# A change to a kernel

A Trainium2 kernel in Tile. Each change is traced through the code before it is run; then its result is given, and at the end why.

## The inputs

From the reference program:

~~~python
D_MODEL = 1024
BATCH = 1
SEQ = 512
DEPTH = 1
N_HEADS = 8
HEAD_DIM = 128
GDN_WIDTH = N_HEADS * HEAD_DIM
SC_WIDTH = D_MODEL
CONV_W = 3
CHUNK = 64
D_FF = 4 * D_MODEL
LN_EPS = 1e-5
RMS_EPS = 1e-6
L2_EPS = 1e-6
DEEPNORM_ALPHA = (2 * DEPTH) ** 0.25
DEEPNORM_BETA = (8 * DEPTH) ** -0.25
IN_SPLITS = (3 * GDN_WIDTH,
             GDN_WIDTH,
             2 * N_HEADS,
             2 * N_HEADS,
             SC_WIDTH,
             SC_WIDTH,
             SC_WIDTH,
             D_MODEL,
             D_MODEL)
IN_COLS = sum(IN_SPLITS)
kernel_name = 'hybrid_gdn_shortconv_deepnorm_encoder'
_drawn_inputs = setup_inputs
def setup_inputs(seed: int = 0) -> dict:
    key = jax.random.key(seed)
    ks = jax.random.split(key, 20)
    f32 = jnp.float32
    nrm = lambda k, shape, s: jax.random.normal(k, shape, f32) * s
    x = jax.random.normal(ks[0], (BATCH, SEQ, D_MODEL), f32)
    w_in = nrm(ks[1], (DEPTH, D_MODEL, IN_COLS), D_MODEL ** -0.5)
    conv_qkv = nrm(ks[2], (DEPTH, CONV_W, 3 * GDN_WIDTH), CONV_W ** -0.5)
    a_log = jnp.log(jax.random.uniform(ks[3], (DEPTH, 2, N_HEADS), f32, 1.0, 16.0))
    dt = jnp.exp(jax.random.uniform(ks[4], (DEPTH, 2, N_HEADS), f32,
                                    math_log(1e-3), math_log(1e-1)))
    dt_bias = dt + jnp.log(-jnp.expm1(-dt))
    gdn_norm_w = 1.0 + nrm(ks[5], (DEPTH, HEAD_DIM), 0.02)
    w_o_gdn = nrm(ks[6], (DEPTH, GDN_WIDTH, D_MODEL), GDN_WIDTH ** -0.5)
    conv_sc = nrm(ks[7], (DEPTH, CONV_W, SC_WIDTH), CONV_W ** -0.5)
    w_o_sc = nrm(ks[8], (DEPTH, SC_WIDTH, D_MODEL), SC_WIDTH ** -0.5)
    w_out = nrm(ks[9], (DEPTH, D_MODEL, D_MODEL), DEEPNORM_BETA * D_MODEL ** -0.5)
    ln1_g = 1.0 + nrm(ks[10], (DEPTH, D_MODEL), 0.02)
    ln1_b = nrm(ks[11], (DEPTH, D_MODEL), 0.02)
    w_up = nrm(ks[12], (DEPTH, D_MODEL, D_FF), D_MODEL ** -0.5)
    b_up = nrm(ks[13], (DEPTH, D_FF), 0.02)
    w_down = nrm(ks[14], (DEPTH, D_FF, D_MODEL), DEEPNORM_BETA * D_FF ** -0.5)
    b_down = nrm(ks[15], (DEPTH, D_MODEL), 0.02)
    ln2_g = 1.0 + nrm(ks[16], (DEPTH, D_MODEL), 0.02)
    ln2_b = nrm(ks[17], (DEPTH, D_MODEL), 0.02)
    return {'x': x, 'w_in': w_in, 'conv_qkv': conv_qkv, 'a_log': a_log, 'dt_bias': dt_bias,
            'gdn_norm_w': gdn_norm_w, 'w_o_gdn': w_o_gdn, 'conv_sc': conv_sc, 'w_o_sc': w_o_sc,
            'w_out': w_out, 'ln1_g': ln1_g, 'ln1_b': ln1_b, 'w_up': w_up, 'b_up': b_up,
            'w_down': w_down, 'b_down': b_down, 'ln2_g': ln2_g, 'ln2_b': ln2_b}
def setup_inputs(seed=0):
    import zlib
    import numpy as np
    out = dict(_drawn_inputs(seed))
    spreads = {}
    factors = {'gdn_norm_w': 22.599,
     'ln1_g': 2.792,
     'ln1_b': 2.751,
     'b_up': 4.773,
     'b_down': 18.726,
     'ln2_g': 8.122,
     'ln2_b': 8.191}
    for name, (base, spread) in spreads.items():
        noise = np.random.default_rng([zlib.crc32(name.encode()), seed]).standard_normal(out[name].shape)
        drawn = base * np.exp(spread * noise) if base else spread * noise
        out[name] = jnp.asarray(drawn.astype(out[name].dtype))
    for name, factor in factors.items():
        out[name] = (out[name] * factor).astype(out[name].dtype)
    return out
~~~

## The kernel

This version passes the check below. Parts that the changes do not touch are left out, as marked.

~~~python
# ... lines 1 to 4 stand in the diff
from concourse.masks import make_identity
from concourse._compat import with_exitstack
F32 = mybir.dt.float32
F32R = mybir.dt.float32r
I32 = mybir.dt.int32
AF = mybir.ActivationFunctionType
ALU = mybir.AluOpType
AX = mybir.AxisListType
P = 128
NT = 512
D = 1024
KT = D // P
NH = 8
NCH = 4
DFF = 4096
KF = DFF // P
TT = NT // P
ALPHA = 2.0 ** 0.25
# ... lines 23 to 28 stand in the diff
    ctx: ExitStack,
    tc: tile.TileContext,
    xT: bass.AP,
    x: bass.AP,
    w_in: bass.AP,
    w_ab: bass.AP,
    cw_qkv: bass.AP,
# ... lines 36 to 50 left out
    diag: bass.AP,
    out: bass.AP,
):
    nc = tc.nc
    act = nc.scalar.activation
    tt = nc.vector.tensor_tensor
    stt = nc.vector.scalar_tensor_tensor
    cons = ctx.enter_context(tc.tile_pool(name="cons", bufs=1))
    wpool = ctx.enter_context(tc.tile_pool(name="wpool", bufs=2))
    slab = ctx.enter_context(tc.tile_pool(name="slab", bufs=1))
    psum = ctx.enter_context(tc.tile_pool(name="psum", bufs=1, space=bass.MemoryType.PSUM))
    dram = ctx.enter_context(tc.tile_pool(name="dram", bufs=1, space=bass.MemoryType.DRAM))
    def ps(kind, name, shape=(P, NT)):
        return psum.tile(list(shape), F32, tag=kind, name=name, bufs={"m": 2, "g": 2, "l": 1, "s": 2, "o": 1}[kind])
# ... lines 65 to 87 stand in the diff
    wab = gnear.tile([P, KT, 32], F32, tag="lx", name="wab", bufs=2)
    wabs = gnear.tile([P, KT, 64], F32R, tag="dec", name="wabs", bufs=1)
    ones = cons.tile([P, P], F32, name="ones")
    nc.vector.memset(ones, 1.0)
    warm = ps("l", "warm")
    for i in range(10):
        nc.tensor.matmul(warm[:, :P], ones, ones, start=True, stop=True)
    first = {}
    def load_first(blk, half):
        if half == 0:
            first[blk] = (wpool.tile([P, KT * P], F32, tag="raw", name=f"raw_in{blk}", bufs=3),
                          *(wpool.tile([P, KT * P], F32R, tag=t, name=f"{t}_in{blk}") for t in ("wh", "wl")))
        c = slice(half * 4 * P, (half + 1) * 4 * P)
        raw, wh, wl = (t[:, c] for t in first[blk])
        nc.sync.dma_start(out=raw, in_=w_in[blk][:, c])
        split(wh, wl, raw)
    nc.sync.dma_start(out=wab, in_=w_ab)
    split(wabs[:, :, :32], wabs[:, :, 32:], wab)
    for k in range(KT):
        xr = slab.tile([P, NT], F32, tag="C", name=f"xr{k}", bufs=8)
        nc.sync.dma_start(out=xr, in_=xT[k])
        split(xh[k], xl[k], xr, nc.gpsimd if k == 3 else None)
        if k in FIRST:
            load_first(*FIRST[k])
    ident = cons.tile([P, P], F32, name="ident")
    make_identity(nc, ident)
    tri, madd = [], []
    for d in range(2):
        t = cons.tile([P, P], F32, name=f"tri{d}")
        m = cons.tile([P, P], F32, name=f"madd{d}")
        sg = 1 if d == 0 else -1
        nc.gpsimd.affine_select(out=t, in_=ones, pattern=[[sg, P]], compare_op=ALU.is_ge,
                                fill=0.0, base=0, channel_multiplier=-sg)
        nc.gpsimd.memset(m, 0.0)
        nc.gpsimd.affine_select(out=m, in_=m, pattern=[[sg, P]], compare_op=ALU.is_ge,
# ... lines 123 to 132 stand in the diff
    nc.sync.dma_start(out=cws, in_=cw_sc)
    alog = cons.tile([P, 16], F32, name="alog")
    nc.sync.dma_start(out=alog, in_=a_log.partition_broadcast(P))
    dtb = cons.tile([P, 16], F32, name="dtb")
    nc.sync.dma_start(out=dtb, in_=dt_bias.partition_broadcast(P))
    nw = cons.tile([P, 1], F32, name="nw")
    nc.sync.dma_start(out=nw, in_=norm_w)
    nwn = cons.tile([P, 1], F32, name="nwn")
    nc.vector.tensor_scalar(out=nwn, in0=nw, scalar1=-(128.0 ** 0.5), scalar2=None, op0=ALU.mult)
    bup = cons.tile([P, KF], F32, name="bup")
    nc.sync.dma_start(out=bup, in_=b_up)
    epsl = cons.tile([P, 1], F32, name="epsl")
    nc.vector.memset(epsl, LN_EPS)
# ... lines 146 to 151 stand in the diff
        for o, wk, xk in parts if k == 0 else parts[::-1]:
            nc.tensor.matmul(o, wk, xk, start=(k == 0 and xk is xh[0]), stop=(k == KT - 1 and xk is xh[k]))
    abT = gnear.tile([64, NT], F32, tag="lx", name="abT", bufs=2)
    nc.vector.tensor_copy(out=abT, in_=pab[:64])
    id2 = cons.tile([64, 32], F32, name="id2")
    for i in range(2):
        nc.vector.tensor_copy(out=id2[32 * i:32 * i + 32], in_=ident[32 * i:32 * i + 32, 32 * i:32 * i + 32])
    pabt = ps("g", "pabt")
    for c in range(NCH):
        nc.tensor.matmul(pabt[:, c * 32:(c + 1) * 32], abT[:, c * P:(c + 1) * P], id2, start=True, stop=True)
    ab = cons.tile([P, NCH, 32], F32, name="ab")
    nc.vector.tensor_copy(out=ab, in_=pabt[:, :NCH * 32].rearrange("p (c j) -> p c j", j=32))
    def sm(name, shape=(P, NCH, 16)):
        return cons.tile(list(shape), F32, name=name)
    scr = gnear.tile([P, 8, NCH, 16], F32, tag="dec", name="scr", bufs=1)
    av = scr[:, 0]
    tt(out=av, in0=ab[:, :, 0:16], in1=dtb.unsqueeze(1).broadcast_to([P, NCH, 16]), op=ALU.add)
    ea = sm("ea", (P, 16))
    act(out=ea, in_=alog, func=AF.Exp)
# ... lines 171 to 177 stand in the diff
    zz = scr[:, 4]
    tt(out=zz, in0=ex, in1=den, op=ALU.mult)
    z2 = scr[:, 5]
    tt(out=z2, in0=zz, in1=zz, op=ALU.mult)
    pl = scr[:, 6]
    nc.vector.tensor_scalar(out=pl, in0=z2, scalar1=2.0 / 17.0, scalar2=2.0 / 15.0, op0=ALU.mult, op1=ALU.add)
    tt(out=pl, in0=pl, in1=z2, op=ALU.mult)
    for j in (13, 11, 9, 7, 5, 3):
        stt(out=pl, in0=pl, scalar=2.0 / j, in1=z2, op0=ALU.add, op1=ALU.mult)
    stt(out=pl, in0=pl, scalar=2.0, in1=zz, op0=ALU.add, op1=ALU.mult)
    stt(out=pl, in0=av, scalar=0.0, in1=pl, op0=ALU.max, op1=ALU.add)
    gg = sm("gg", (P, 2, NCH, 8))
    for d in range(2):
        stt(out=gg[:, d], in0=pl[:, :, 8 * d:8 * d + 8], scalar=-1.0,
            in1=ea[:, 8 * d:8 * d + 8].unsqueeze(1).broadcast_to([P, NCH, 8]), op0=ALU.mult, op1=ALU.mult)
    be = sm("be", (P, 2, NCH, 8))
    for d in range(2):
        act(out=be[:, d], in_=ab[:, :, 16 + 8 * d:24 + 8 * d], func=AF.Exp, scale=-1.0)
    nc.vector.tensor_scalar(out=be, in0=be, scalar1=1.0, scalar2=None, op0=ALU.add)
    nc.vector.reciprocal(out=be, in_=be)
    nc.vector.tensor_scalar(out=be, in0=be, scalar1=-1.0, scalar2=None, op0=ALU.mult)
    pgc = ps("g", "pgc")
# ... lines 200 to 203 left out
    gc = sm("gc", (P, 2, NCH, 8))
    gcf = gc.rearrange("p d c h -> p (d c h)")
    nc.vector.tensor_copy(out=gcf, in_=pgc[:, 0:64])
    egc = sm("egc", (P, 2, NCH, 8))
    act(out=egc.rearrange("p d c h -> p (d c h)"), in_=gcf, func=AF.Exp)
    egl = sm("egl", (P, 2, NCH, 8))
    act(out=egl.rearrange("p d c h -> p (d c h)"), in_=pgc[:, 64:128], func=AF.Exp)
    ekd = sm("ekd", (P, 2, NCH, 8))
    ekdf = ekd.rearrange("p d c h -> p (d c h)")
    tt(out=ekdf, in0=pgc[:, 64:128], in1=gcf, op=ALU.subtract)
    act(out=ekdf, in_=ekdf, func=AF.Exp)
    pgt = ps("g", "pgt")
    nc.tensor.transpose(pgt[:64, :P], gcf, ident)
    gct = sm("gct", (64, P))
# ... lines 218 to 273 stand in the diff
        nc.vector.tensor_reduce(out=sq4, in_=q2t.rearrange("p (c b f) -> p b c f", b=4, f=32), axis=AX.X, op=ALU.add)
        sqd = dram.tile([4, 32, 4, NCH], F32, tag="sqd", name=f"sqd{h}", bufs=2)
        nc.sync.dma_start(out=sqd.rearrange("a t b c -> (a t) b c"), in_=sq4)
# ... lines 277 to 309 stand in the diff
                cs = slice(c * P, (c + 1) * P)
# ... lines 311 to 374 stand in the diff
            for c in range(NCH):
                for a in range(nq):
                    o = a ^ 1
# ... lines 378 to 383 stand in the diff
                for a in range(nq):
                    o = a ^ 1
                    nc.tensor.matmul(pyv[sl[a], c, :], x_[sl[o], c, :], N[sl[o], a % 2, c, sl[o]], start=True, stop=True)
            for a in range(nq):
                o = a ^ 1
                if a % 2 == 0:
                    nc.vector.tensor_copy(out=N[sl[a], 0, :, sl[o]], in_=pyv[sl[a]])
                else:
                    act(out=N[sl[a], 1, :, sl[o]], in_=pyv[sl[a]], func=AF.Copy)
        def inv32(a, c):
# ... lines 394 to 437 stand in the diff
    def gdn_end(h, ss, ot):
        so = gdn.tile([P, NCH], F32, tag="so", name=f"so{h}", bufs=2)
# ... lines 440 to 471 stand in the diff
        h = late.tile([P, KT, NT], F32R, tag="BH", name=f"{name}h", bufs=1)
        l = late.tile([P, KT, NT], F32R, tag="BL", name=f"{name}l", bufs=1)
        return h, l, [h[:, k, :] for k in range(KT)], [l[:, k, :] for k in range(KT)]
    _, _, sh, sl = pair16("s")
    for c in range(8):
        split(sh[c], sl[c], s32[c])
    yb = []
    for c in range(8):
        pyb = proj(w_o_sc[c], sh, sl, f"osc{c}")
        t = slab.tile([P, NT], F32, tag="C", name=f"yb{c}", bufs=8)
        act(out=t, in_=pyb, func=AF.Copy)
        yb.append(t)
    for c in range(8):
        pgb = proj(w_in[B_GB + c], xh, xl, f"in{B_GB + c}")
        t = slab.tile([P, NT], F32, tag="zt", name=f"sgb{c}", bufs=2)
# ... lines 487 to 493 stand in the diff
    sga = []
    for c in range(8):
        pga = proj(w_in[B_GA + c], xh, xl, f"in{B_GA + c}")
        t = slab.tile([P, NT], F32, tag="D", name=f"sga{c}", bufs=8)
        act(out=t, in_=pga, func=AF.Sigmoid)
        sga.append(t)
    ffn = ctx.enter_context(tc.tile_pool(name="ffn", bufs=1, side="right"))
    lnc = {}
    for nm, src in (("g", ln1_g), ("b", ln1_b), ("bd", b_down)):
        lnc[nm] = ffn.tile([P, D], F32, tag=nm, name=f"ln_{nm}")
        nc.sync.dma_start(out=lnc[nm], in_=src.partition_broadcast(P))
    xs = []
    for t in range(TT):
        xt_ = ffn.tile([P, D], F32, tag="xs", name=f"xs{t}", bufs=4)
        nc.sync.dma_start(out=xt_, in_=x[t])
        xs.append(xt_)
    mh = [slab.tile([P, NT], F32R, tag="A", name=f"mh{c}", bufs=16) for c in range(8)]
    ml = [slab.tile([P, NT], F32R, tag="A", name=f"ml{c}", bufs=16) for c in range(8)]
    for c in range(8):
        pya = proj(w_o_gdn[c], oh, ol, f"ogd{c}")
        tt(out=sga[c], in0=pya, in1=sga[c], op=ALU.mult)
        nc.gpsimd.tensor_tensor(out=sga[c], in0=sga[c], in1=yb[c], op=ALU.add)
        split(mh[c], ml[c], sga[c])
    def row_stats(y, n, name):
        w = D // n
        st6 = ffn.tile([P, n, 6], F32, tag=f"bn{n}", name=f"bn{name}", bufs=2)
        def part(j):
# ... lines 521 to 530 left out
    def load_w2(src, name):
        raw = wpool.tile([P, D], F32, tag="raw", name=f"raw_{name}", bufs=3)
        nc.sync.dma_start(out=raw, in_=src)
        wh = ffn.tile([P, D], F32R, tag="w2h", name=f"wh_{name}", bufs=4)
        wl = ffn.tile([P, D], F32R, tag="w2l", name=f"wl_{name}", bufs=4)
# ... lines 536 to 555 left out
    def finish1(t, accs):
        y = xs[t]
        part, end = row_stats(y, 2, f"1_{t}")
# ... lines 559 to 563 left out
        stt(out=y, in0=y, scalar=mv[:, 0:1], in1=lnc["g"], op0=ALU.subtract, op1=ALU.mult)
        stt(out=y, in0=y, scalar=rs, in1=lnc["b"], op0=ALU.mult, op1=ALU.add)
# ... lines 566 to 584 left out
        r = slab.tile([P, NT], F32, tag="zt", name=f"r{f}", bufs=2)
# ... lines 586 to 591 left out
    for f in range(HEAD):
        w = load_w(w_up[f], f"up{f}") if f < 2 else load_w2(w_up[f], f"up{f}")
        acc = ps("m" if f % 2 == 0 else "g", f"psup{f}")
# ... lines 595 to 599 left out
    for f in range(HEAD, KF):
        acc = proj(w_up[f], x1h, x1l, f"up{f}", kind="m" if f % 2 == 0 else "g")
# ... lines 602 to 609 left out
            hpair[k] = (wpool.tile([P, 2, NT], F32R, tag="wh", name=f"hh{k}"), wpool.tile([P, 2, NT], F32R, tag="wl", name=f"hl{k}"))
# ... lines 611 to 614 left out
    def finish2(t, accs):
# ... lines 616 to 618 left out
        part, end = row_stats(y, n, f"2_{t}")
# ... lines 620 to 641 left out
def _layout(x, w_in, conv_qkv, a_log, dt_bias, gdn_norm_w, w_o_gdn, conv_sc, w_o_sc, w_out,
# ... lines 643 to 645 left out
    def blocks(w):
        n = w.shape[1] // P
        return c(w.reshape(KT, P, n, P).transpose(2, 1, 0, 3)).reshape(n, P, KT * P)
    w = w_in[0]
    return {
        "xT": c(x[0].T).reshape(KT, P, NT),
        "x": c(x[0]).reshape(TT, P, D),
        "w_in": blocks(np.concatenate([w[:, :4096], w[:, 4128:]], axis=1)),
        "w_ab": c(w[:, 4096:4128].reshape(KT, P, 32).transpose(1, 0, 2)),
        "cw_qkv": c(conv_qkv[0].reshape(3, 24, P).transpose(2, 1, 0)),
        "a_log": c(a_log[0]).reshape(16),
        "dt_bias": c(dt_bias[0]).reshape(16),
        "norm_w": c(gdn_norm_w[0]).reshape(P, 1),
        "w_o_gdn": blocks(w_o_gdn[0]),
        "cw_sc": c(conv_sc[0].reshape(3, 8, P).transpose(2, 1, 0)),
        "w_o_sc": blocks(w_o_sc[0]),
        "w_out": c(w_out[0]).reshape(KT, P, D),
        "ln1_g": c(ln1_g[0]),
        "ln1_b": c(ln1_b[0]),
        "w_up": blocks(w_up[0]),
        "b_up": c(b_up[0].reshape(KF, P).T),
        "w_down": c(w_down[0]).reshape(KF, P, D),
# ... lines 668 to 674 stand in the diff
    import concourse.bacc as bacc
    from concourse.bass_utils import run_bass_kernel_spmd
    nc = bacc.Bacc("TRN2", target_bir_lowering=False, num_devices=1)
    arrays, args = {}, []
    for name, a in _layout(**{k: np.asarray(v) for k, v in inputs.items()}).items():
        arrays[f"in_{name}"] = a
        args.append(nc.dram_tensor(f"in_{name}", a.shape, mybir.dt.from_np(a.dtype), kind="ExternalInput").ap())
    args.append(nc.dram_tensor("out_y", (TT, P, D), F32, kind="ExternalOutput").ap())
# ... lines 683 to 685 left out
    return r.results[0]["out_y"].reshape(1, NT, D)
~~~

## The check

Each version is built for the chip and then run in the instruction-level simulator with its race detector on. The run must end, and the outputs must be finite and agree with the reference within bounds. A version can fail by a data race, a semaphore race, a deadlock, NaN or inf, wrong values, a read of memory that it has not written, or a refusal by the build. The simulator fills memory that was never written with NaN and refuses most reads of bytes that still belong to an earlier tile. Tile gives a tile its slot at its first write; tiles of one tag take their slots in the order in which the code first writes them, while other ready work may be reordered; a deadlock over slots is found when the kernel is built. The race detector takes semaphore waits and drains, with what follows from them, as order. Queue order serves between TensorE's matmuls and transposes, except in the row-tile case below; on another engine it does not order a compute instruction's write after an earlier compute instruction's read, whatever the distance. It also counts as data races, when nothing orders them, two engines on one PSUM bank and 32-partition quadrant, reads included; two matmuls from different row tiles of one tiling mode into one bank and quadrant; and two Pool instructions in which different Q7 cores both read or both write the same 16 partitions, the cores being counted from each operand's start partition. A wait on an engine's compute instruction covers its earlier compute instructions. Most reads of SBUF or PSUM bytes last written under another tensor's name are refused, padding included.

## Change 1, to the kernel above

~~~diff
--- before.py
+++ after.py
@@ -1,4 +1,4 @@
-from contextlib import ExitStack
+from contextlib import ExitStack, nullcontext
 import concourse.bass as bass
 import concourse.tile as tile
 from concourse import mybir
@@ -23,6 +23,27 @@
 LN_EPS = 1e-5
 NEG = -1e30
 FIRST = {0: (8, 0), 1: (8, 1), 3: (0, 0), 5: (0, 1)}
+REST = (7, 3, 2, 3, 2, 3, 2, 5, 4)
+BEGIN0 = (0, 6, 7, 8, 9, 11, 13, 14, 14, 14, 15, 17, 19, 21, 25, 25)
+KEYS0 = 4
+BEGIN = (0, 4, 5, 6, 7, 9, 16, 20, 21, 21, 22, -17, -15, -13, -9, -9)
+KEYS = 13
+MID = (2, 3, 4, 5, 6, 7, 8, 9, 10, 11, 12, 13, 14, 15, 16, 17, 18, 26, 32, 33, 34, 37, 39)
+MID0 = tuple(range(37, 53)) + (53, 62, 66, 67, 69, 73, 76)
+FAR = (0, 0, 2, 2, 4, 6, 9, 9, 11, 13, 16, 18, 20, 23, 24, 26, 34)
+SPLIT_AT = 1
+LOW_AFTER = 2
+CONV = ((1, 2, 2), (1, 2, 2), (1, 2, 2), (2, 2))
+SC = (1, 1, 1)
+Z = (0, 0)
+SUB_POOL = True
+QL_POOL = False
+RS_POOL = True
+KT_BUFS = 3
+WL_POOL = ()
+MANUAL = {mybir.EngineType.PE, mybir.EngineType.DVE, mybir.EngineType.Activation, mybir.EngineType.Pool}
+Y_BUFS = 3
+RG = 4
 B_Q, B_K, B_V, B_Z, B_SB, B_SC, B_SX, B_GA, B_GB = (8 * i for i in range(9))
 @with_exitstack
 def kernel_body(
@@ -65,23 +86,58 @@
     def split(hi, lo, src, lo_eng=None):
         act(out=hi, in_=src, func=AF.Copy)
         (lo_eng or nc.vector).tensor_tensor(out=lo, in0=src, in1=hi.bitcast(F32), op=ALU.subtract)
-    def load_w(src, name):
+    def load_raw(src, name):
         raw = wpool.tile([P, KT * P], F32, tag="raw", name=f"raw_{name}", bufs=3)
         nc.sync.dma_start(out=raw, in_=src)
+        return raw
+    def split_w(raw, name):
         wh = wpool.tile([P, KT * P], F32R, tag="wh", name=f"wh_{name}")
         wl = wpool.tile([P, KT * P], F32R, tag="wl", name=f"wl_{name}")
+        pool = name.startswith("in") and int(name[2:]) % 8 in WL_POOL
+        def low():
+            with tc.high_priority():
+                (nc.gpsimd if pool else nc.vector).tensor_tensor(out=wl, in0=raw, in1=wh.bitcast(F32), op=ALU.subtract)
         with tc.high_priority():
-            split(wh, wl, raw, nc.gpsimd if name.startswith("in") and int(name[2:]) % 2 else None)
+            act(out=wh, in_=raw, func=AF.Copy)
+        later(LOW_AFTER, low)
         return wh, wl
-    def proj(src, mh, ml, name, kind="m", w=None):
+    def load_w(src, name):
+        return split_w(load_raw(src, name), name)
+    loads, splits = [], []
+    clock, pending = [None], []
+    def later(steps, fn):
+        if clock[0] is None:
+            fn()
+        else:
+            pending.append((clock[0] + steps, fn))
+    def tick():
+        clock[0] += 1
+        for item in [p for p in pending if p[0] <= clock[0]]:
+            pending.remove(item)
+            item[1]()
+    def proj_steps(src, mh, ml, name, kind="m", w=None):
         wh, wl = w or load_w(src, name)
         acc = ps(kind, f"ps_{name}")
         for k in range(KT):
+            if k == 0 and loads:
+                loads.pop(0)()
+            if k == SPLIT_AT and splits:
+                splits.pop(0)()
             c = slice(k * P, (k + 1) * P)
             nc.tensor.matmul(acc, wh[:, c], mh[k], start=(k == 0), stop=False)
             nc.tensor.matmul(acc, wh[:, c], ml[k], start=False, stop=False)
             nc.tensor.matmul(acc, wl[:, c], mh[k], start=False, stop=(k == KT - 1))
+            if k != KT - 1:
+                yield
         return acc
+    def run(steps):
+        while True:
+            try:
+                next(steps)
+            except StopIteration as e:
+                return e.value
+    def proj(*a, **kw):
+        return run(proj_steps(*a, **kw))
     gnear = tc.alloc_tile_pool(name="gnear", bufs=1)
     xh = [slab.tile([P, NT], F32R, tag="A", name=f"xh{k}", bufs=16) for k in range(KT)]
     xl = [slab.tile([P, NT], F32R, tag="A", name=f"xl{k}", bufs=16) for k in range(KT)]
@@ -123,10 +179,12 @@
                                 fill=NEG, base=0, channel_multiplier=-sg)
         tri.append(t)
         madd.append(m)
-    dmask = cons.tile([P, 8, 32], F32, name="dmask")
-    dadd = cons.tile([P, 8, 32], F32, name="dadd")
+    dmask = cons.tile([P, 32], F32, name="dmask")
+    for a in range(4):
+        q = slice(32 * a, 32 * a + 32)
+        nc.vector.tensor_scalar(out=dmask[q], in0=ident[q, q], scalar1=-1.0, scalar2=1.0, op0=ALU.mult, op1=ALU.add)
+    dadd = cons.tile([32 * RG, 32 // RG, 32], F32, name="dadd")
     nc.sync.dma_start(out=dadd, in_=diag)
-    nc.vector.tensor_scalar(out=dmask, in0=dadd, scalar1=-1.0, scalar2=1.0, op0=ALU.mult, op1=ALU.add)
     cwq = cons.tile([P, 24, 3], F32, name="cwq")
     nc.sync.dma_start(out=cwq, in_=cw_qkv)
     cws = cons.tile([P, 8, 3], F32, name="cws")
@@ -146,6 +204,8 @@
     s32 = [None] * NH
     on = [slab.tile([P, NT], F32, tag="D", name=f"on{h}", bufs=8) for h in range(NH)]
     gdn = tc.alloc_tile_pool(name="gdn", bufs=1, side="right")
+    urgent = ExitStack()
+    urgent.enter_context(tc.high_priority())
     pab = ps("g", "pab")
     for k in range(KT):
         parts = [(pab[:64], wabs[:, k, :], xh[k]), (pab[:32], wabs[:, k, :32], xl[k])]
@@ -171,7 +231,7 @@
     na = scr[:, 1]
     stt(out=na, in0=av, scalar=-1.0, in1=av, op0=ALU.mult, op1=ALU.max)
     ex = scr[:, 2]
-    act(out=ex, in_=na, func=AF.Exp, scale=-1.0)
+    after = act(out=ex, in_=na, func=AF.Exp, scale=-1.0)
     den = scr[:, 3]
     nc.vector.tensor_scalar(out=den, in0=ex, scalar1=2.0, scalar2=None, op0=ALU.add)
     nc.vector.reciprocal(out=den, in_=den)
@@ -218,56 +278,107 @@
     nc.vector.tensor_copy(out=gct, in_=pgt[:64, :P])
     gcd = dram.tile([64, P], F32, name="gcd")
     nc.sync.dma_start(out=gcd, in_=gct)
+    urgent.close()
     gcd_v = gcd.rearrange("(d c h) t -> h (d c) t", d=2, c=NCH)
     mt = gnear.tile([P, NCH, 64], F32, tag="mt", name="mt", bufs=1)
     nc.gpsimd.memset(mt, 0.0)
-    def conv(y, acc, w, eng_src):
-        act(out=y, in_=eng_src, func=AF.Copy, scale=w[:, 1:2])
-        stt(out=y[:, 1:NT], in0=acc[:, 0:NT - 1], scalar=w[:, 0:1], in1=y[:, 1:NT], op0=ALU.mult, op1=ALU.add)
-        stt(out=y[:, 0:NT - 1], in0=acc[:, 1:NT], scalar=w[:, 2:3], in1=y[:, 0:NT - 1], op0=ALU.mult, op1=ALU.add)
+    def conv(y, acc, w, when, then=None):
+        def middle():
+            act(out=y, in_=acc, func=AF.Copy, scale=w[:, 1:2])
+            later(when[1], taps)
+        def taps():
+            stt(out=y[:, 1:NT], in0=acc[:, 0:NT - 1], scalar=w[:, 0:1], in1=y[:, 1:NT], op0=ALU.mult, op1=ALU.add)
+            stt(out=y[:, 0:NT - 1], in0=acc[:, 1:NT], scalar=w[:, 2:3], in1=y[:, 0:NT - 1], op0=ALU.mult, op1=ALU.add)
+            if then:
+                later(when[2], then)
+        later(when[0], middle)
     def qkv_head(h):
-        y = gdn.tile([P, 3, NT], F32, tag="y", name=f"y{h}", bufs=4)
+        y = gdn.tile([P, 3, NT], F32, tag="y", name=f"y{h}", bufs=Y_BUFS)
+        ys[h] = y
         for j, blk in enumerate((B_K + h, B_Q + h, B_V + h)):
-            acc = proj(w_in[blk], xh, xl, f"in{blk}", w=first[blk][1:] if blk in first else None)
-            with tc.high_priority():
-                conv(y[:, j, :], acc, cwq[:, blk, :], acc)
-        for j in range(3):
-            act(out=y[:, j], in_=y[:, j], func=AF.Silu)
-        return y
+            acc = yield from proj_steps(w_in[blk], xh, xl, f"in{blk}", w=first[blk][-2:])
+            def silu(j=j):
+                with tc.issue_after(after.ins) if h == 0 else nullcontext():
+                    act(out=y[:, j], in_=y[:, j], func=AF.Silu)
+            conv(y[:, j, :], acc, cwq[:, blk, :], CONV[j], silu)
+            if j < 2:
+                yield
     def sc_block(c):
-        pc = proj(w_in[B_SC + c], xh, xl, f"in{B_SC + c}")
+        pc = yield from proj_steps(w_in[B_SC + c], xh, xl, f"in{B_SC + c}", w=first.get(B_SC + c))
         u = gnear.tile([P, NT], F32, tag="u", name=f"u{c}", bufs=1)
-        act(out=u, in_=pc, func=AF.Copy)
-        px = proj(w_in[B_SX + c], xh, xl, f"in{B_SX + c}")
-        tt(out=u, in0=px, in1=u, op=ALU.mult)
+        later(SC[0], lambda: act(out=u, in_=pc, func=AF.Copy))
+        yield
+        px = yield from proj_steps(w_in[B_SX + c], xh, xl, f"in{B_SX + c}", w=first.get(B_SX + c))
+        later(SC[1], lambda: tt(out=u, in0=px, in1=u, op=ALU.mult))
         s = slab.tile([P, NT], F32, tag="C", name=f"s{c}", bufs=8)
-        conv(s, u, cws[:, c, :], u)
-        pb = proj(w_in[B_SB + c], xh, xl, f"in{B_SB + c}")
-        tt(out=s, in0=pb, in1=s, op=ALU.mult)
+        conv(s, u, cws[:, c, :], CONV[3])
+        yield
+        pb = yield from proj_steps(w_in[B_SB + c], xh, xl, f"in{B_SB + c}", w=first.get(B_SB + c))
+        later(SC[2], lambda: tt(out=s, in0=pb, in1=s, op=ALU.mult))
         s32[c] = s
     def rsqrt(v, name):
+        eng = nc.gpsimd if RS_POOL else nc.vector
         y = gdn.tile([P, NCH], F32, tag=f"nry{name[0]}", name=f"nry{name}", bufs=2)
         t = gdn.tile([P, NCH], F32, tag=f"nrt{name[0]}", name=f"nrt{name}", bufs=2)
         nc.vector.tensor_scalar(out=t.bitcast(I32), in0=v.bitcast(I32), scalar1=1, scalar2=None, op0=ALU.logical_shift_right)
         nc.vector.tensor_scalar(out=y.bitcast(I32), in0=t.bitcast(I32), scalar1=-1.0, scalar2=float(0x5F3759DF),
                                 op0=ALU.mult, op1=ALU.add)
         for _ in range(3):
-            tt(out=t, in0=y, in1=y, op=ALU.mult)
-            stt(out=t, in0=t, scalar=-0.5, in1=v, op0=ALU.mult, op1=ALU.mult)
-            stt(out=y, in0=t, scalar=1.5, in1=y, op0=ALU.add, op1=ALU.mult)
+            eng.tensor_tensor(out=t, in0=y, in1=y, op=ALU.mult)
+            eng.tensor_tensor(out=t, in0=t, in1=v, op=ALU.mult)
+            eng.tensor_scalar(out=t, in0=t, scalar1=-0.5, scalar2=1.5, op0=ALU.mult, op1=ALU.add)
+            eng.tensor_tensor(out=y, in0=t, in1=y, op=ALU.mult)
         return y
-    def gdn_local(h, qk):
+    def gdn_keys(h):
+        qk = ys[h]
         pk = ps("g", f"pk{h}")
         for c in range(NCH):
             nc.tensor.transpose(pk[:, c * P:(c + 1) * P], qk[:, 0, c * P:(c + 1) * P], ident)
-        kt = gdn.tile([P, NCH, P], F32, tag="kt", name=f"kt{h}", bufs=2)
+        kt = gdn.tile([P, NCH, P], F32, tag="kt", name=f"kt{h}", bufs=KT_BUFS)
         act(out=kt.rearrange("p c d -> p (c d)"), in_=pk, func=AF.Copy)
         ss = gdn.tile([P, 2, NCH], F32, tag="ss", name=f"ss{h}", bufs=3)
         sqj = gdn.tile([P, P], F32, tag="sqj", name=f"sqj{h}", bufs=1)
         for c in range(NCH):
             act(out=sqj, in_=kt[:, c, :], func=AF.Square, accum_out=ss[:, 0, c:c + 1])
+        heads[h] = qk, kt, ss
+        yield
+    heads = {}
+    def gdn_local(h):
+        grow = gdn.tile([P, 2 * NCH, P], F32, tag="grow", name=f"grow{h}", bufs=3)
+        nc.sync.dma_start(out=grow, in_=gcd_v[h].partition_broadcast(P))
+        yield
+        dec = gnear.tile([P, 2 * NCH, P], F32, tag="dec", name=f"dec{h}", bufs=1)
+        for c in range(NCH):
+            for d in range(2):
+                stt(out=dec[:, d * NCH + c, :], in0=grow[:, d * NCH + c, :], scalar=gc[:, d, c, h:h + 1], in1=madd[d],
+                    op0=ALU.subtract, op1=ALU.add)
+            yield
+        act(out=dec, in_=dec, func=AF.Exp)
+        act(out=grow, in_=grow, func=AF.Exp)
+        yield
+        qk, kt, ss = heads[h]
+        nc.vector.tensor_scalar(out=ss[:, 0], in0=ss[:, 0], scalar1=1e-6, scalar2=None, op0=ALU.add)
+        rk2 = gdn.tile([P, NCH], F32, tag="rk2", name=f"rk2{h}", bufs=2)
+        nc.vector.reciprocal(out=rk2, in_=ss[:, 0, :])
+        nbr = gdn.tile([P, 2, NCH], F32, tag="nbr", name=f"nbr{h}", bufs=2)
+        tt(out=nbr, in0=be[:, :, :, h], in1=rk2.unsqueeze(1).broadcast_to([P, 2, NCH]), op=ALU.mult)
+        nbk = gdn.tile([P, 2, NCH], F32, tag="nbk", name=f"nbk{h}", bufs=3)
+        tt(out=nbk, in0=nbr, in1=ekd[:, :, :, h], op=ALU.mult)
+        tt(out=dec, in0=dec, in1=nbr.rearrange("p d c -> p (d c)").unsqueeze(2).broadcast_to([P, 2 * NCH, P]), op=ALU.mult)
+        yield
+        qh = gnear.tile([P, 2, NT], F32R, tag="qh", name=f"qh{h}", bufs=1)
+        ql = gnear.tile([P, 2, NT], F32R, tag="ql", name=f"ql{h}", bufs=1)
+        act(out=qh, in_=qk[:, 0:2], func=AF.Copy)
+        yield
+        tt(out=ql, in0=qk[:, 0:2], in1=qh.bitcast(F32), op=ALU.subtract)
+        yield
         q2 = gnear.tile([P, NT], F32, tag="lx", name=f"q2{h}", bufs=2)
         nc.gpsimd.tensor_tensor(out=q2, in0=qk[:, 1, :], in1=qk[:, 1, :], op=ALU.mult)
+        qd = grow.rearrange("p (d c) t -> p d c t", d=2)
+        nc.gpsimd.tensor_tensor(
+            out=qd, in0=qd,
+            in1=qk[:, 1, :].rearrange("p (c t) -> p c t", t=P).unsqueeze(1).broadcast_to([P, 2, NCH, P]), op=ALU.mult)
+        yield
         q2t = gnear.tile([P, NT], F32, tag="lx", name=f"q2t{h}", bufs=2)
         nc.vector.transpose(out=q2t, in_=q2)
         sq4 = gdn.tile([P, 4, NCH], F32, tag="sq4", name=f"sq4{h}", bufs=2)
@@ -277,33 +388,9 @@
         sqp = gdn.tile([P, 4, NCH], F32, tag="sqp", name=f"sqp{h}", bufs=2)
         for b in range(4):
             nc.sync.dma_start(out=sqp[32 * b:32 * b + 32], in_=sqd.rearrange("a t b c -> b t a c")[b])
-        nc.vector.tensor_reduce(out=ss[:, 1, :], in_=sqp.rearrange("p a c -> p c a"), axis=AX.X, op=ALU.add)
-        nc.vector.tensor_scalar(out=ss[:, 0], in0=ss[:, 0], scalar1=1e-6, scalar2=None, op0=ALU.add)
-        nc.vector.tensor_scalar(out=ss[:, 1], in0=ss[:, 1], scalar1=1e-6, scalar2=None, op0=ALU.add)
-        rk = rsqrt(ss[:, 0, :], f"k{h}")
-        nrm = gdn.tile([P, NCH], F32, tag="nrm", name=f"nrm{h}", bufs=2)
-        tt(out=nrm, in0=ss[:, 0, :], in1=rk, op=ALU.mult)
-        rk2 = gdn.tile([P, NCH], F32, tag="rk2", name=f"rk2{h}", bufs=2)
-        nc.vector.reciprocal(out=rk2, in_=ss[:, 0, :])
-        nbr = gdn.tile([P, 2, NCH], F32, tag="nbr", name=f"nbr{h}", bufs=2)
-        tt(out=nbr, in0=be[:, :, :, h], in1=rk2.unsqueeze(1).broadcast_to([P, 2, NCH]), op=ALU.mult)
-        nbk = gdn.tile([P, 2, NCH], F32, tag="nbk", name=f"nbk{h}", bufs=3)
-        tt(out=nbk, in0=nbr, in1=ekd[:, :, :, h], op=ALU.mult)
-        grow = gdn.tile([P, 2 * NCH, P], F32, tag="grow", name=f"grow{h}", bufs=3)
-        nc.sync.dma_start(out=grow, in_=gcd_v[h].partition_broadcast(P))
-        dec = gnear.tile([P, 2 * NCH, P], F32, tag="dec", name=f"dec{h}", bufs=1)
-        for d in range(2):
-            for c in range(NCH):
-                stt(out=dec[:, d * NCH + c, :], in0=grow[:, d * NCH + c, :], scalar=gc[:, d, c, h:h + 1], in1=madd[d],
-                    op0=ALU.subtract, op1=ALU.add)
-        act(out=dec, in_=dec, func=AF.Exp)
-        nc.vector.tensor_tensor(out=dec, in0=dec, in1=nbr.rearrange("p d c -> p (d c)").unsqueeze(2)
-                                .broadcast_to([P, 2 * NCH, P]), op=ALU.mult)
-        qh = gnear.tile([P, 2, NT], F32R, tag="qh", name=f"qh{h}", bufs=1)
-        ql = gnear.tile([P, 2, NT], F32R, tag="ql", name=f"ql{h}", bufs=1)
-        split(qh, ql, qk[:, 0:2], nc.gpsimd)
         na_ = gdn.tile([P, 2, 2, NCH, P], F32, tag="na", name=f"na{h}", bufs=2)
         for g2 in range(2):
+            yield
             pg = ps("g", f"pg{h}_{g2}")
             for cc in range(2):
                 c = 2 * g2 + cc
@@ -311,64 +398,74 @@
                 for i, (l_, r_) in enumerate(((qh, qh), (qh, ql), (ql, qh))):
                     nc.tensor.matmul(pg[:, cc * 256:(cc + 1) * 256], l_[:, 0, cs], r_[:, 0:2, cs], start=(i == 0), stop=(i == 2))
             pgv = pg.rearrange("p (c j t) -> p j c t", c=2, j=2)
-            for d in range(2):
-                for j in range(2):
+            for j in range(2):
+                for d in range(2):
                     tt(out=na_[:, d, j, 2 * g2:2 * g2 + 2, :], in0=pgv[:, j],
                        in1=dec[:, d * NCH + 2 * g2:d * NCH + 2 * g2 + 2, :], op=ALU.mult)
         N = na_[:, :, 0]
+        yield
+        dg = gnear.tile([P, 2, NCH, 32], F32, tag="dg", name=f"dg{h}", bufs=2)
+        xd = dram.tile([8, 4, 32, 32], F32, tag="xd", name=f"xd{h}", bufs=2)
+        xo = dram.tile([8, 4, 32, 32], F32, tag="xo", name=f"xo{h}", bufs=2)
+        for a in range(4):
+            q = slice(32 * a, 32 * a + 32)
+            act(out=dg[q, 0], in_=N[q, 0, :, q], func=AF.Copy)
+            nc.vector.transpose(out=dg[q, 1], in_=N[q, 1, :, q])
+        dgf = dg.rearrange("p d c j -> p (d c) j")
+        tt(out=dgf, in0=dgf, in1=dmask.unsqueeze(1).broadcast_to([P, 8, 32]), op=ALU.mult)
+        nc.sync.dma_start(out=xd.rearrange("x a i j -> (a i) x j"), in_=dgf)
+        X = gnear.tile([32 * RG, 32 // RG, 32], F32, tag="X", name=f"X{h}", bufs=1)
+        Nb = gnear.tile([32 * RG, 32, 32], F32, tag="Nb", name=f"Nb{h}", bufs=1)
+        for g in range(RG):
+            nc.sync.dma_start(out=Nb.rearrange("(b g) i j -> g b (i j)", g=RG)[g],
+                              in_=xd.rearrange("x a i j -> (x a) (i j)"))
+            nc.sync.dma_start(out=X.rearrange("(b g) r j -> g b r j", g=RG)[g],
+                              in_=xd.rearrange("x a (r g) j -> g (x a) r j", g=RG)[g])
+        yield
         pv = ps("g", f"pv{h}")
         for c in range(NCH):
             nc.tensor.transpose(pv[:, c * P:(c + 1) * P], qk[:, 2, c * P:(c + 1) * P], ident)
         vt = gdn.tile([P, NCH, P], F32, tag="vt", name=f"vt{h}", bufs=2)
         act(out=vt.rearrange("p c d -> p (c d)"), in_=pv, func=AF.Copy)
-        dg = gnear.tile([P, 2, NCH, 32], F32, tag="dg", name=f"dg{h}", bufs=2)
-        xd = dram.tile([4, 8, 32, 32], F32, tag="xd", name=f"xd{h}", bufs=2)
-        xo = dram.tile([4, 8, 32, 32], F32, tag="xo", name=f"xo{h}", bufs=2)
-        for a in range(4):
-            q = slice(32 * a, 32 * a + 32)
-            act(out=dg[q, 0], in_=N[q, 0, :, q], func=AF.Copy)
-            nc.vector.transpose(out=dg[q, 1], in_=N[q, 1, :, q])
-            nc.sync.dma_start(out=xd[a].rearrange("x i j -> i x j"), in_=dg[q].rearrange("p d c j -> p (d c) j"))
-        X = gnear.tile([P, 8, 32], F32, tag="X", name=f"X{h}", bufs=1)
-        Nb = gnear.tile([P, 32, 32], F32, tag="Nb", name=f"Nb{h}", bufs=1)
-        for g in range(4):
-            nc.sync.dma_start(out=X.rearrange("(b g) r j -> g b r j", g=4)[g],
-                              in_=xd.rearrange("a x (r g) j -> g (a x) r j", g=4)[g])
-            nc.sync.dma_start(out=Nb.rearrange("(b g) i j -> g b (i j)", g=4)[g],
-                              in_=xd.rearrange("a x i j -> (a x) (i j)"))
+        yield
+        rk = rsqrt(ss[:, 0, :], f"k{h}")
+        nrm = gdn.tile([P, NCH], F32, tag="nrm", name=f"nrm{h}", bufs=2)
+        nc.gpsimd.tensor_tensor(out=nrm, in0=ss[:, 0, :], in1=rk, op=ALU.mult)
         nc.gpsimd.tensor_tensor(out=vt, in0=vt, in1=nrm.unsqueeze(2).broadcast_to([P, NCH, P]), op=ALU.mult)
-        act(out=grow, in_=grow, func=AF.Exp)
-        qd = grow.rearrange("p (d c) t -> p d c t", d=2)
-        nc.gpsimd.tensor_tensor(
-            out=qd, in0=qd,
-            in1=qk[:, 1, :].rearrange("p (c t) -> p c t", t=P).unsqueeze(1).broadcast_to([P, 2, NCH, P]), op=ALU.mult)
-        tt(out=X, in0=X, in1=dmask, op=ALU.mult)
-        tmp = gnear.tile([P, 8 * 31], F32, tag="xt", name=f"xt{h}", bufs=1)
-        for k in range(1, 31):
-            n, r = 31 - k, (k + 3) // 4
-            t = tmp[:, :r * n].rearrange("p (i j) -> p i j", j=n)
-            tt(out=t, in0=X[:, 0:r, k:k + 1].broadcast_to([P, r, n]),
-               in1=Nb[:, k:k + 1, k + 1:32].broadcast_to([P, r, n]), op=ALU.mult)
-            tt(out=X[:, 0:r, k + 1:32], in0=X[:, 0:r, k + 1:32], in1=t, op=ALU.add)
-        tt(out=X, in0=X, in1=dadd, op=ALU.add)
-        for g in range(4):
-            nc.sync.dma_start(out=xo.rearrange("a x (r g) j -> g (a x) r j", g=4)[g],
-                              in_=X.rearrange("(b g) r j -> g b r j", g=4)[g])
+        yield
+        sub = (nc.gpsimd if SUB_POOL and h else nc.vector).tensor_tensor
+        tmp = gnear.tile([32 * RG, 512], F32, tag="xt", name=f"xt{h}", bufs=1)
+        np_, Q = 15, 32 * RG
+        t = tmp[:, :np_ * 32].rearrange("p (m j) -> p m j", j=32)
+        along = Nb.rearrange("p i j -> p (i j)")[:, 34:34 + 66 * (np_ - 1) + 1:66]
+        sub(out=t, in0=along.unsqueeze(2).broadcast_to([Q, np_, 32]), in1=Nb[:, 2:31:2, :], op=ALU.mult)
+        sub(out=Nb[:, 1:30:2, :], in0=Nb[:, 1:30:2, :], in1=t, op=ALU.add)
+        for k in range(1, 31, 2):
+            yield
+            n, r = 31 - k, (k + RG) // RG
+            t = tmp[:, :r * 2 * n].rearrange("p (i m j) -> p i m j", m=2, j=n)
+            sub(out=t, in0=X[:, 0:r, k:k + 2].unsqueeze(3).broadcast_to([Q, r, 2, n]),
+               in1=Nb[:, k:k + 2, k + 1:32].unsqueeze(1).broadcast_to([Q, r, 2, n]), op=ALU.mult)
+            for m in range(2):
+                sub(out=X[:, 0:r, k + 1:32], in0=X[:, 0:r, k + 1:32], in1=t[:, :, m], op=ALU.add)
+        sub(out=X, in0=X, in1=dadd, op=ALU.add)
+        for g in range(RG):
+            nc.sync.dma_start(out=xo.rearrange("x a (r g) j -> g (x a) r j", g=RG)[g],
+                              in_=X.rearrange("(b g) r j -> g b r j", g=RG)[g])
+        yield
         U = gnear.tile([P, 2, NCH, 32], F32, tag="U", name=f"U{h}", bufs=1)
-        for a in range(4):
-            nc.sync.dma_start(out=U[32 * a:32 * a + 32].rearrange("p d c j -> p (d c) j"),
-                              in_=xo[a].rearrange("x i j -> i x j"))
+        nc.sync.dma_start(out=U.rearrange("p d c j -> p (d c) j"), in_=xo.rearrange("x a i j -> (a i) x j"))
+        nc.vector.tensor_reduce(out=ss[:, 1, :], in_=sqp.rearrange("p a c -> p c a"), axis=AX.X, op=ALU.add)
+        nc.vector.tensor_scalar(out=ss[:, 1], in0=ss[:, 1], scalar1=1e-6, scalar2=None, op0=ALU.add)
+        yield
         qs = [slice(32 * a, 32 * a + 32) for a in range(4)]
-        for a in range(4):
-            nc.vector.tensor_copy(out=N[qs[a], 0, :, qs[a]], in_=U[qs[a], 0])
-            nc.vector.transpose(out=N[qs[a], 1, :, qs[a]], in_=U[qs[a], 1])
+        U2 = gnear.tile([P, NCH, 32], F32, tag="U2", name=f"U2{h}", bufs=1)
         nc.vector.transpose(out=mt[qs[0], :, 0:32], in_=U[qs[0], 0])
-        nc.vector.transpose(out=mt[qs[1], :, 32:64], in_=U[qs[1], 0])
+        nc.vector.transpose(out=U2[qs[2]], in_=U[qs[2], 0])
         act(out=mt[qs[2], :, 0:32], in_=U[qs[2], 1], func=AF.Copy)
         act(out=mt[qs[3], :, 32:64], in_=U[qs[3], 1], func=AF.Copy)
-        U2 = gnear.tile([P, NCH, 32], F32, tag="U2", name=f"U2{h}", bufs=1)
-        nc.vector.transpose(out=U2[qs[2]], in_=U[qs[2], 0])
-        def level(w, nq, first_, nm):
+        def level(w, nq, first_, nm, then=None):
+            yield
             px_ = ps("l", f"px{nm}_{h}")
             pxv = px_[:, :NCH * w].rearrange("p (c t) -> p c t", t=w)
             sl = [slice(w * a, w * a + w) for a in range(nq)]
@@ -378,6 +475,10 @@
                     nc.tensor.matmul(pxv[sl[o], c, :], N[sl[a], a % 2, c, sl[o]], first_(a, c), start=True, stop=True)
             x_ = gnear.tile([P, NCH, w], F32, tag=f"lx{w}", name=f"lx{nm}_{h}", bufs=1)
             act(out=x_, in_=pxv, func=AF.Copy)
+            if then:
+                yield
+                then()
+            yield
             py_ = ps("l", f"py{nm}_{h}")
             pyv = py_[:, :NCH * w].rearrange("p (c t) -> p c t", t=w)
             for c in range(NCH):
@@ -394,44 +495,62 @@
             if a % 2:
                 return U[qs[a], 1, c, :]
             return mt[qs[0], c, 0:32] if a == 0 else U2[qs[2], c, :]
-        level(32, 4, inv32, "a")
+        def diagonals():
+            for a in range(4):
+                nc.vector.tensor_copy(out=N[qs[a], 0, :, qs[a]], in_=U[qs[a], 0])
+                nc.vector.transpose(out=N[qs[a], 1, :, qs[a]], in_=U[qs[a], 1])
+        yield from level(32, 4, inv32, "a", diagonals)
+        nc.vector.transpose(out=mt[qs[1], :, 32:64], in_=U[qs[1], 0])
         nc.vector.transpose(out=mt[qs[1], :, 0:32], in_=N[qs[0], 0, :, 32:64])
         nc.vector.transpose(out=mt[qs[2], :, 32:64], in_=N[qs[3], 1, :, 64:96])
-        level(64, 2, lambda a, c: mt[64 * a:64 * a + 64, c, :], "b")
+        yield from level(64, 2, lambda a, c: mt[64 * a:64 * a + 64, c, :], "b")
         return h, qk, kt, vt, N, na_[:, :, 1], qd, nbk, ss
     def gdn_scan(h, qk, kt, vt, W, AT, qd, nbk, ss):
         po = ps("o", f"po{h}")
         S = [None, None]
         first = True
         for i in range(NCH):
-            for d in range(2):
-                c = i if d == 0 else NCH - 1 - i
-                cs = slice(c * P, (c + 1) * P)
-                pc = ps("s", f"pc{h}_{d}_{c}")
-                if i == 0:
-                    R = vt[:, c, :]
-                else:
-                    nc.tensor.matmul(pc[:, 0:P], qk[:, 0, cs], S[d], start=True, stop=True)
-                    R = gdn.tile([P, P], F32, tag="R", name=f"R{h}_{d}_{c}", bufs=2)
-                    stt(out=R, in0=pc[:, 0:P], scalar=egc[:, d, c, h:h + 1], in1=vt[:, c, :], op0=ALU.mult, op1=ALU.add)
-                nc.tensor.matmul(pc[:, P:2 * P], W[:, d, c, :], R, start=True, stop=True)
-                vh = gdn.tile([P, P], F32, tag="vh", name=f"vh{h}_{d}_{c}", bufs=4)
-                act(out=vh, in_=pc[:, P:2 * P], func=AF.Copy)
-                if i != NCH - 1:
+            chunk = (i, NCH - 1 - i)
+            kds = []
+            if i != NCH - 1:
+                for d, c in enumerate(chunk):
                     kd = gdn.tile([P, P], F32, tag="kd", name=f"kd{h}_{d}_{c}", bufs=4)
                     act(out=kd, in_=kt[:, c, :], func=AF.Copy, scale=nbk[:, d, c:c + 1])
-                    nc.tensor.matmul(pc[:, 2 * P:3 * P], kd, vh, start=True, stop=True)
+                    kds.append(kd)
+                yield
+            pcs, vhs, Rs = [], [], []
+            for d, c in enumerate(chunk):
+                pcs.append(ps("s", f"pc{h}_{d}_{c}"))
+                Rs.append(vt[:, c, :])
+            if i:
+                for d, c in enumerate(chunk):
+                    nc.tensor.matmul(pcs[d][:, 0:P], qk[:, 0, c * P:(c + 1) * P], S[d], start=True, stop=True)
+                    Rs[d] = gdn.tile([P, P], F32, tag="R", name=f"R{h}_{d}_{c}", bufs=2)
+                    stt(out=Rs[d], in0=pcs[d][:, 0:P], scalar=egc[:, d, c, h:h + 1], in1=vt[:, c, :], op0=ALU.mult, op1=ALU.add)
+                for d, c in enumerate(chunk):
+                    nc.tensor.matmul(po[:, c * P:(c + 1) * P], qd[:, d, c, :], S[d], start=False, stop=False, skip_group_check=True)
+                yield
+            for d, c in enumerate(chunk):
+                nc.tensor.matmul(pcs[d][:, P:2 * P], W[:, d, c, :], Rs[d], start=True, stop=True)
+                vh = gdn.tile([P, P], F32, tag="vh", name=f"vh{h}_{d}_{c}", bufs=4)
+                act(out=vh, in_=pcs[d][:, P:2 * P], func=AF.Copy)
+                vhs.append(vh)
+            yield
+            if i != NCH - 1:
+                for d, c in enumerate(chunk):
+                    ds = pcs[d][:, 2 * P:3 * P]
+                    nc.tensor.matmul(ds, kds[d], vhs[d], start=True, stop=True)
                     Sn = gdn.tile([P, P], F32, tag="S", name=f"S{h}_{d}_{c}", bufs=4)
                     if i == 0:
-                        act(out=Sn, in_=pc[:, 2 * P:3 * P], func=AF.Copy)
+                        act(out=Sn, in_=ds, func=AF.Copy)
                     else:
-                        stt(out=Sn, in0=S[d], scalar=egl[:, d, c, h:h + 1], in1=pc[:, 2 * P:3 * P], op0=ALU.mult, op1=ALU.add)
-                nc.tensor.matmul(po[:, cs], AT[:, d, c, :], vh, start=first, stop=False, skip_group_check=True)
+                        stt(out=Sn, in0=S[d], scalar=egl[:, d, c, h:h + 1], in1=ds, op0=ALU.mult, op1=ALU.add)
+                    S[d] = Sn
+            for d, c in enumerate(chunk):
+                nc.tensor.matmul(po[:, c * P:(c + 1) * P], AT[:, d, c, :], vhs[d], start=first, stop=False, skip_group_check=True)
                 first = False
-                if i != 0:
-                    nc.tensor.matmul(po[:, cs], qd[:, d, c, :], S[d], start=False, stop=False, skip_group_check=True)
-                if i != NCH - 1:
-                    S[d] = Sn
+            if i != NCH - 1:
+                yield
         ot = gdn.tile([P, NCH, P], F32, tag="ot", name=f"ot{h}", bufs=1)
         act(out=ot.rearrange("p c d -> p (c d)"), in_=po, func=AF.Copy)
         return h, ss, ot
@@ -440,32 +559,93 @@
         sqj = gdn.tile([P, P], F32, tag="sqo", name=f"sqo{h}", bufs=1)
         for c in range(NCH):
             act(out=sqj, in_=ot[:, c, :], func=AF.Square, accum_out=so[:, c:c + 1])
+        yield
         stt(out=so, in0=ss[:, 1, :], scalar=128.0 * 128.0 * 1e-6, in1=so, op0=ALU.mult, op1=ALU.add)
         ro = rsqrt(so, f"o{h}")
-        tt(out=ot, in0=ot, in1=ro.unsqueeze(2).broadcast_to([P, NCH, P]), op=ALU.mult)
+        nc.gpsimd.tensor_tensor(out=ot, in0=ot, in1=ro.unsqueeze(2).broadcast_to([P, NCH, P]), op=ALU.mult)
+        yield
         pt = ps("s", f"pot{h}")
         for c in range(NCH):
             nc.tensor.transpose(pt[:, c * P:(c + 1) * P], ot[:, c, :], ident)
         act(out=on[h], in_=pt, func=AF.Copy, scale=nwn)
     def z_block(c):
-        pz = proj(w_in[B_Z + c], xh, xl, f"in{B_Z + c}")
+        pz = yield from proj_steps(w_in[B_Z + c], xh, xl, f"in{B_Z + c}", w=first.get(B_Z + c))
         zt = slab.tile([P, NT], F32, tag="zt", name=f"zt{c}", bufs=2)
-        act(out=zt, in_=pz, func=AF.Silu)
-        nc.gpsimd.tensor_tensor(out=on[c], in0=zt, in1=on[c], op=ALU.mult)
-    done = None
-    for h in range(NH):
-        qk = qkv_head(h)
-        if h > 1:
-            sc_block(h - 2)
-        new = gdn_scan(*gdn_local(h, qk))
-        if done:
-            gdn_end(*done)
-        done = new
-    gdn_end(*done)
-    for c in (6, 7):
-        sc_block(c)
-    for c in range(7):
-        z_block(c)
+        later(Z[0], lambda: act(out=zt, in_=pz, func=AF.Silu))
+        later(Z[1], lambda: nc.gpsimd.tensor_tensor(out=on[c], in0=zt, in1=on[c], op=ALU.mult))
+    ys = [None] * NH
+    near = {h: None for h in range(NH)}
+    state = {}
+    def blocks(kind, c):
+        return {"qkv": (B_K + c, B_Q + c, B_V + c), "sc": (B_SC + c, B_SX + c, B_SB + c), "z": (B_Z + c,)}[kind]
+    rest = [("sc", c) for c in range(8)] + [("z", c) for c in range(7)]
+    others = [blk for what in rest for blk in blocks(*what)]
+    assert sum(REST) == len(others)
+    order = list(blocks("qkv", 0))
+    for h in range(NH + 1):
+        if h + 1 < NH:
+            order += blocks("qkv", h + 1)
+        order += [others.pop(0) for _ in range(REST[h])]
+    raws = {}
+    for blk in order[2:]:
+        def load(blk=blk):
+            raws[blk] = load_raw(w_in[blk], f"in{blk}")
+        def halve(blk=blk):
+            first[blk] = split_w(raws.pop(blk), f"in{blk}")
+        loads.append(load)
+        splits.append(halve)
+    splits.insert(0, lambda: None)
+    def local(h):
+        state[h] = yield from gdn_local(h)
+    def scan_end(h):
+        done = yield from gdn_scan(*state[h])
+        yield
+        yield from gdn_end(*done)
+    def filler(part):
+        for kind, c in part:
+            yield from {"qkv": qkv_head, "sc": sc_block, "z": z_block}[kind](c)
+            yield
+    def step(g):
+        try:
+            next(g)
+            return True
+        except StopIteration:
+            return False
+    run(filler([("qkv", 0)]))
+    fill = filler(rest)
+    with tc.manual_schedule(engines=MANUAL):
+        clock[0] = 0
+        mid = local(0)
+        for h in range(NH + 1):
+            own = filler([("qkv", h + 1)]) if h + 1 < NH else None
+            far = scan_end(h - 1) if h else None
+            new = local(h + 1) if h + 1 < NH else None
+            L = KT * (REST[h] + (3 if own else 0))
+            for u in range(L):
+                if h == 0:
+                    if u == KEYS0:
+                        run(gdn_keys(0))
+                    for _ in range(BEGIN0.count(u)):
+                        step(mid)
+                if far and u in FAR:
+                    step(far)
+                if mid and u in (MID if h else MID0):
+                    step(mid)
+                if new:
+                    v = u if h else u - L + 40
+                    if v == KEYS:
+                        run(gdn_keys(h + 1))
+                    for _ in range(BEGIN.count(u - L) + (BEGIN.count(v) if v >= 0 else 0)):
+                        step(new)
+                step(own if own and u < 3 * KT else fill)
+                tick()
+            for g in (mid, far):
+                if g:
+                    run(g)
+            mid = new
+        while pending:
+            tick()
+    clock[0] = None
     gnear.release()
     late = tc.alloc_tile_pool(name="late", bufs=1)
     def pair16(name):
@@ -487,7 +667,7 @@
         act(out=t, in_=pgb, func=AF.Sigmoid)
         nc.gpsimd.tensor_tensor(out=yb[c], in0=t, in1=yb[c], op=ALU.mult)
     _, _, oh, ol = pair16("o")
-    z_block(7)
+    run(z_block(7))
     for c in range(8):
         split(oh[c], ol[c], on[c])
     gdn.release()
@@ -668,7 +848,7 @@
         "b_down": c(b_down[0]),
         "ln2_g": c(ln2_g[0]),
         "ln2_b": c(ln2_b[0]),
-        "diag": np.tile(np.eye(32, dtype=np.float32).reshape(8, 4, 32).transpose(1, 0, 2), (32, 1, 1)),
+        "diag": np.tile(np.eye(32, dtype=np.float32).reshape(32 // RG, RG, 32).transpose(1, 0, 2), (32, 1, 1)),
     }
 def kernel(**inputs):
     import numpy as np
~~~

### Trace

1. The hunks in order.
 - Import of `nullcontext`.
 - Schedule constants `REST`, `BEGIN0`, `BEGIN`, `MID`, `MID0`, `FAR`, `CONV` and others.
 - `load_w` becomes `load_raw` plus `split_w`, with queues `loads`, `splits`, `pending` (tags "raw" 3, "wh"/"wl" 2 by default). `proj` becomes the generator `proj_steps`.
 - `dmask` becomes [P, 32], built from `ident`; `dadd` keeps 128x8x32.
 - `urgent` priority surrounds the gate preamble.
 - `conv`, `qkv_head` and `sc_block` emit late; "y" goes from 4 to 3 slots.
 - `rsqrt` moves partly to Pool; "kt" goes to 3 slots.
 - `gdn_local` is reordered with yields. `xd`/`xo` become [8,4,32,32], and the substitution takes two columns a trip, on Pool for h > 0.
 - Diagonal writes move inside `level`.
 - `gdn_scan` and `gdn_end` become generators.
 - A driver runs under `tc.manual_schedule(engines=MANUAL)`, covering PE, DVE, Activation and Pool.
 - `z_block(7)` runs through `run`; `diag` is written with `RG`.

2. Weight pipeline. `order[2:]` feeds `loads`, and `splits` has one leading no-op. Block i at k=0 loads block i+2 and at k=1 splits block i+1, whose raw was loaded one block earlier. Block 0 (`B_K`) loads 16 and splits nothing. Block 1 (`B_Q`) splits 16, taking the "wh" slot of block 0, already consumed. The late `low` comes at k=3 of the block before use. `sum(REST)` is 31 and the others are 8*3+7 = 31. Each block takes eight steps (seven yields plus one after it), so `own` ends exactly at u = 24 and `fill` matches `order`. Closed.

3. Conv timing. The K block ends at u=7. The middle is emitted at the end of u=7, the taps after u=9 and the silu after u=11; `KEYS = 13` reads it later. Q ends at u=15 and its silu comes after u=19; `qh` is at u=20. V's silu comes after u=27; `pv` is at L-9, 31 at the smallest. Each "m" tile has its readers emitted before the second next tile starts. Closed.

4. Two-column substitution. `along` starts at flat 34 = Nb[1,2] with step 66, so it takes Nb[1,2], Nb[3,4], ..., Nb[29,30]: 15 values against rows 2..30. Row k becomes Nb[k] + Nb[k,k+1]*Nb[k+1]. Then X += X[k]*Nb'[k] + X[k+1]*Nb[k+1] equals the two old trips. At j=k+1 the extra terms carry Nb[k+1,k+1], which `dmask` zeroed in `dg` before `xd` was written. Rows: k=1 gives r=1, k=15 gives r=4, k=29 gives r=8 and n=2. `tmp` needs 480 of 512 at most. Closed.

5. Layouts. `xd` is x,a,i,j; `(a i) x j` on write matches partition 32a+i of `dg`. X and Nb take partition 4b+g with b=(x a), and `dadd` carries row 4r+g at partition g mod 4. `xo` returns to `U` through the same order. Closed.

6. Pool operands: `sub`, `rsqrt`, `nrm`, `vt` and `ot` all lie in SBUF from partition 0, so no PSUM is touched, which the Trainium skill's PSUM page forbids for GpSimd. Closed.

7. Diagonals in `level`. The px products read off-diagonal blocks of `N`, `diagonals` writes the diagonal ones, and py then reads them. `mt[qs[1], :, 32:64]` is first needed in level b. Closed.

8. Segments of `gdn_local`, counted by yields: S1 grow; S2-S5 dec; S6 exps; S7 norms; S8 `qh`; S9 `ql`; S10 `q2`,`qd`; S11 `q2t`; S12 `pg` 0; S13 `pg` 1; S14 `dg`; S15 `pv`; S16 `rk`; S17 the Nb fold; S18-S32 the 15 trips; S33 U; S34 transposes; S35-S37 level a; S38-S39 level b. That is 39, and `BEGIN` (16) plus `MID` (23) is 39. S12 falls at u = L-17. X(h) ends at S32, u=17; X(h+1) starts at S14, u=L-13, 27 at the smallest. Closed.

9. Segments of `scan_end`: A1-A3 for i=0 (kd; vh; S and AT); A4-A7 for i=1; A8-A11 for i=2; A12 R, A13 W and vh, A14 AT and `ot` for i=3; then three of `gdn_end`. That is 17, and `FAR` has 17 entries. But 0, 2 and 9 are repeated, and the driver says `if far and u in FAR:` followed by a single `step(far)`. `BEGIN` instead uses `.count(u)`. So only 14 steps happen, at 0,2,4,6,9,11,13,16,18,20,23,24,26,34. A11 is at u=23, A12 at 24, A13 at 26, A14 at 34; the three `gdn_end` segments wait for the final `run(g)`.

10. Does some slot need the scan sooner? `na_` has `bufs=2`. In loop h, `na(h+1)` takes the slot of `na(h-1)`, which `gdn_scan(h-1)` reads as `W` and `AT` up to A14. The first write of `na(h+1)` is in S12: `tt(out=na_[:, d, j, ...], in0=pgv[:, j], ...)`, on DVE.

11. Loop 1: L = 8*(3+3) = 48, so S12 is at u=31. A12 and A13 are already emitted; A14 is at 34. Its AT matmuls need `na(0)` and `vhs`, issued at u=26. The PE work between, block steps, px and `pg` 1, needs DVE results emitted before 31. DVE merely stalls until A14. No cycle.

12. Loop 2: L = 8*(2+3) = 40, so S12 is at u=23. The driver does far first (A11), then mid, then new, so `tt` writing `na(3)` enters DVE's order at 23. It must wait for the slot of `na(1)`. That slot frees only after A13's `nc.tensor.matmul(pcs[d][:, P:2 * P], W[:, d, c, :], Rs[d], ...)` and A14's AT matmuls. `Rs[d]` for i=3 comes from A12's `stt(out=Rs[d], in0=pcs[d][:, 0:P], ...)`, emitted at u=24, on DVE, behind the S12 `tt`. DVE is listed in `MANUAL`, so code order holds there. The `tt` waits for a matmul that waits for an `stt` behind the `tt`: a cycle.

13. Can anything break it? `na_` is one tile for W and AT, so no half frees early. Had each repeated entry been stepped twice, A14 would have fallen on the fourteenth entry, 23, just before S12 in the same trip; the printed test does not do that. For "vt", vt(3) is written at u=31, after A12 at 24; "y", "kt", "ss" and "grow" have three slots for three live heads. Only "na" closes a cycle.

14. Weighing: the arithmetic, layouts and operand rules checked hold. The slot cycle on "na" in loop 2 does not depend on timing, given code order on DVE, and slots are settled at build time, before any simulated value. The forecast is a deadlock found by the build. What remains uncertain is whether `manual_schedule` holds DVE strictly to code order.

Verdict before the run: it deadlocks (chance of passing: 6 in 100).

### Result

The version deadlocked.

~~~text
DeadlockException: Deadlock detected!
Tile raw_in20_2278 (needed by I-2279, InstDMACopy from kernel.py::91) is waiting for a slot of tag 'raw' of pool 'wpool' (bufs=3); all of that tag's slots are held by raw_in12_2021, raw_in35_1910, raw_in4_2147.
Tile na3_1983 (needed by I-2002, InstTensorTensor from kernel.py::403) is waiting for a slot of tag 'na' of pool 'gdn' (bufs=2); all of that tag's slots are held by na1_895, na2_1390.
Tile grow5_2867 (needed by I-2868, InstDMACopy from kernel.py::348) is waiting for a slot of tag 'grow' of pool 'gdn' (bufs=3); all of that tag's slots are held by grow2_1121, grow3_1714, grow4_2274.
If the tiles on a line above must be live at the same time, raise bufs= for their tag or give some of them another tag.
  line 863, in kernel: with tile.TileContext(nc) as tc:
~~~

## Trying a fix

Steps 9, 10 and 12 found it: the message's na3 waits while na1 and na2 hold both slots of "na", because `u in FAR` ignores repeats. The repair must step `far` once per entry, putting A14 before S12 at u=23; `MID` and `MID0` hold no repeats.

~~~diff
--- before.py
+++ after.py
@@ -628,5 +628,5 @@
                     for _ in range(BEGIN0.count(u)):
                         step(mid)
-                if far and u in FAR:
+                for _ in range(FAR.count(u) if far else 0):
                     step(far)
                 if mid and u in (MID if h else MID0):
~~~

All 17 entries now act. A12 falls at u=18, A13 at 20 and A14 at 23, and `far` is stepped before `new`, so na(1)'s last readers precede the first write of na(3). The other 40-step loops follow the same order, and vt(3) at u=31 is later still. No tile grows. The remaining risk is a race or a value fault that the build's deadlock hid; the traced arithmetic and slots make a pass likely. Chance of passing: 85 in 100.

The patched version passed the check.

The run confirms that stepping `far` once per entry removes the deadlock and that no other fault within the check's reach lay behind it; the patched version was not run on a chip. The patch cures the fault and gives up nothing of the change. "All 17 entries now act" fails in the last loop: L is 32, entry 34 is never reached, and `run(g)` finishes `far`. A third "na" slot is another place, if SBUF has room.

## Why change 1 failed

By the rule in "The check", Tile gives a slot at the first write. The message fits the reading that DVE, listed in `MANUAL`, keeps the driver's order. So everything on that engine that the last readers of the old tile wait for, directly or through the queue order of another engine, must be emitted before the write that reuses its slot. A reader on another engine may itself be emitted later, as A14 is in loop 1. Before the change, `gdn_scan` of one head was emitted whole before `gdn_local` of the next, so two "na" slots were enough.

On a chip. The build stops while the instructions are being ordered, so no program exists and nothing reaches a chip.

The trace in hindsight. Right outcome, right cause. Steps 9, 10 and 12 decided it, and the counts on which they rest hold.

One small slip, step 2: "The late `low` comes at k=3". With `LOW_AFTER = 2` set in the k=1 trip, the second `tick` closes the k=2 trip, so it is emitted there.

The message fits step 14's premise that DVE keeps code order, though it names the waiting write and not the `stt` behind it. It also bears out step 11, since na2 holds a slot and so loop 1 got past na0. The patched version passed with only the stepping of `far` changed, which bears out step 13's remark on doubled entries. No deciding step rested on left-out lines.

To carry over. When a hand-written schedule lists trip numbers with repeats, check whether the driver tests membership or counts them. Then take each first write that reuses a slot on an engine held to code order, beginning with the shortest loop. Check that nothing which the old tile's last readers wait for, directly or through another engine, stands behind that write.
